# A change to a kernel

A Trainium2 kernel in Tile. Each change is traced through the code before it is run; then its result is given, and at the end why.

## The inputs

From the reference program:

~~~python
D_MODEL = 1024
BATCH = 1
SEQ = 1024
DEPTH = 2
N_MIXERS = 4
GRID_W = 64
EPS = 1e-6
D_FF = 4 * D_MODEL
ROPE_THETA = 10000.0
NA_HEADS = 16
NA_HEAD_DIM = D_MODEL // NA_HEADS
NA_WIN_ROWS = 8
NA_WIN_COLS = 16
NA_Q_ROWS = 2
NA_COL_BLOCK = NA_WIN_COLS
NA_COL_BAND = 2 * NA_WIN_COLS
GDN_HEADS = 8
GDN_DK = D_MODEL // GDN_HEADS
GDN_DV = D_MODEL // GDN_HEADS
GDN_CONV = 5
GDN_CHUNK = 64
MLA_HEADS = 16
MLA_Q_RANK = 3 * D_MODEL // 4
MLA_KV_RANK = D_MODEL // 4
MLA_NOPE = 64
MLA_ROPE = 32
MLA_V = 64
MLA_Q_BLOCK = 128
RET_HEADS = 8
RET_DK = D_MODEL // RET_HEADS
RET_DV = 2 * D_MODEL // RET_HEADS
RET_CHUNK = 128
kernel_name = 'hybrid_bidir_na_gdn_mla_retention'
~~~

The reference program's inputs, by name, type and shape:

~~~text
x: float32 [1, 1024, 1024]
na_norm: float32 [1, 1024]
na_w_qkv: float32 [1, 1024, 3072]
na_rpb: float32 [1, 16, 15, 31]
na_w_o: float32 [1, 1024, 1024]
gdn_norm: float32 [1, 1024]
gdn_w_in: float32 [1, 1024, 4128]
gdn_conv: float32 [1, 3072, 5]
gdn_a_log_f: float32 [1, 8]
gdn_a_log_b: float32 [1, 8]
gdn_dt_bias_f: float32 [1, 8]
gdn_dt_bias_b: float32 [1, 8]
gdn_o_norm: float32 [1, 128]
gdn_w_o: float32 [1, 1024, 1024]
mla_norm: float32 [0, 1024]
mla_w_in: float32 [0, 1024, 1056]
mla_q_norm: float32 [0, 768]
mla_w_uq: float32 [0, 768, 1536]
mla_kv_norm: float32 [0, 256]
mla_w_ukv: float32 [0, 256, 2048]
mla_w_o: float32 [0, 1024, 1024]
ret_norm: float32 [0, 1024]
ret_w_in: float32 [0, 1024, 6144]
ret_gn: float32 [0, 2048]
ret_w_o: float32 [0, 2048, 1024]
mlp_norm: float32 [2, 1024]
mlp_w1: float32 [2, 1024, 4096]
mlp_w2: float32 [2, 4096, 1024]
final_norm: float32 [1024]
~~~

## The kernel

This version passes the check below. Parts that the changes do not touch are left out, as marked.

~~~python
from collections import deque
from contextlib import ExitStack, contextmanager
import concourse.bass as bass
import concourse.tile as tile
from concourse import mybir
from concourse._compat import with_exitstack
FP32 = mybir.dt.float32
F32R = mybir.dt.float32r
AF = mybir.ActivationFunctionType
ALU = mybir.AluOpType
PSUM = bass.MemoryType.PSUM
DRAM = bass.MemoryType.DRAM
P = 128
S = 1024
D = 1024
ND = D // P
NT = S // P
HALF = 512
EPS = 1e-6
class Trunk:
    def __init__(self, ctx, tc, h):
        self.ctx, self.tc, self.nc, self.in_ = ctx, tc, tc.nc, h
        pool = lambda name, **k: ctx.enter_context(tc.tile_pool(name=name, bufs=1, **k))
        self.const = pool("const")
        self.sb = pool("sb")
        self.ps = pool("ps", space=PSUM)
        self.dram = pool("dram", space=DRAM)
        self.wk = self.pw = None
        nc = tc.nc
        c = self.const
        self.ident = c.tile([P, P], FP32, name="ident")
        nc.sync.dma_start(out=self.ident, in_=h["ident"])
        self.ones = c.tile([P, P], FP32, name="ones")
        nc.vector.memset(self.ones, 1.0)
        self.mhalf = c.tile([P, 1], FP32, name="mhalf")
        nc.vector.memset(self.mhalf, -0.5)
        self.phalf = c.tile([P, 1], FP32, name="phalf")
        nc.vector.memset(self.phalf, 0.5)
        self.n = 0
    @contextmanager
    def phase(self, name):
        with self.tc.tile_pool(name=name, bufs=1, reuse_waits="tile") as wk, \
                self.tc.tile_pool(name=name + "_ps", bufs=1, space=PSUM, reuse_waits="tile") as pw:
            self.wk, self.pw = wk, pw
            yield
    def work(self, tag, shape=None, bufs=1, dt=FP32):
        return self.wk.tile(shape or [P, S], dt, tag=tag, name=self.uid(tag), bufs=bufs)
    def bank(self, tag, shape, bufs):
        return self.pw.tile(shape, FP32, tag=tag, name=self.uid(tag), bufs=bufs)
    def uid(self, s):
        self.n += 1
        return f"{s}_{self.n}"
    def big(self, tag, name=None, bufs=1, dt=FP32, shape=None):
        return self.sb.tile(shape or [P, S], dt, tag=tag, name=self.uid(name or tag), bufs=bufs)
    def half(self, tag, bufs=2):
        return (self.wk if tag == "acc" else self.sb).tile([P, HALF], FP32, tag=tag, name=self.uid(tag), bufs=bufs)
    def gain(self, src, tag):
        t = self.const.tile([P, ND], FP32, name=tag)
        self.nc.sync.dma_start(out=t, in_=src.rearrange("(a p) -> p a", p=P))
        return t
    def weight(self, src):
        nc = self.nc
        out = []
        for r0 in range(0, src.shape[0], HALF):
            nk = min(HALF, src.shape[0] - r0) // P
            raw = self.wraw()
            nc.sync.dma_start(out=raw[:, :nk], in_=src[r0:r0 + nk * P].rearrange("(a p) c -> p a c", p=P))
            out += self.split_w(raw, nk)
        return out
    def wraw(self):
        return self.sb.tile([P, 4, P], FP32, tag="wraw", name=self.uid("wraw"), bufs=3)
    def split_w(self, raw, nk=4):
        nc = self.nc
        hi = self.sb.tile([P, 4, P], F32R, tag="whi", name=self.uid("whi"), bufs=3)
        lo = self.sb.tile([P, 4, P], F32R, tag="wlo", name=self.uid("wlo"), bufs=3)
        nc.scalar.copy(out=hi[:, :nk], in_=raw[:, :nk])
        nc.vector.tensor_tensor(out=lo[:, :nk], in0=raw[:, :nk], in1=hi[:, :nk].bitcast(FP32), op=ALU.subtract)
        return [(hi[:, k], lo[:, k]) for k in range(nk)]
    def job(self, w, xs, evac):
        nc = self.nc
        for half in range(2):
            sl = slice(half * HALF, (half + 1) * HALF)
            ps = self.ps.tile([P, HALF], FP32, tag="mm", name=self.uid("mm"), bufs=2)
            n, last = 0, 3 * len(w) - 1
            for (whi, wlo), (xhi, xlo) in zip(w, xs):
                for a, b in ((whi, xhi), (whi, xlo), (wlo, xhi)):
                    nc.tensor.matmul(out=ps, lhsT=a, rhs=b[:, sl], start=n == 0, stop=n == last)
                    n += 1
            evac(half, sl, ps)
    def norm_tile(self, d, gain, st):
        nc = self.nc
        h = self.h[d]
        hi = self.big(f"xhi{d}", dt=F32R)
        lo = self.big(f"xlo{d}", dt=F32R)
        nc.scalar.activation(out=hi, in_=h, func=AF.Copy, scale=gain[:, d:d + 1])
        nc.vector.scalar_tensor_tensor(out=lo, in0=h, scalar=gain[:, d:d + 1], in1=hi.bitcast(FP32),
                                       op0=ALU.mult, op1=ALU.subtract)
        st["x"].append((hi, lo))
        self.sumsq(d, st)
    def sumsq(self, d, st):
# ... lines 101 to 103 left out
        for half in range(2):
            hv = self.h[d][:, half * HALF:(half + 1) * HALF]
            acc = st["acc"][half]
            if d == 0:
                nc.scalar.activation(out=acc, in_=hv, func=AF.Square)
            else:
                sq = self.half("r2")
                nc.scalar.activation(out=sq, in_=hv, func=AF.Square)
                nc.gpsimd.tensor_tensor(out=acc, in0=acc, in1=sq, op=ALU.add)
    def rstd_cols(self, acc):
        nc = self.nc
        ps = self.ps.tile([P, NT], FP32, tag="mm", name=self.uid("mm"), bufs=2)
        for t in range(NT):
            nc.tensor.matmul(out=ps[:, t:t + 1], lhsT=acc[t // 4][:, (t % 4) * P:(t % 4 + 1) * P], rhs=self.ones[:, 0:1],
                             start=True, stop=True)
        r = self.sb.tile([P, NT], FP32, tag="rcol", name=self.uid("rcol"), bufs=2)
        nc.vector.tensor_scalar(out=r, in0=ps, scalar1=1.0 / D, scalar2=EPS, op0=ALU.mult, op1=ALU.add)
        nc.gpsimd.tensor_tensor(out=r, in0=r, in1=self.mhalf.broadcast_to([P, NT]), op=ALU.pow)
        return r
    def norm_end(self, st):
        nc = self.nc
        st["rcol"] = r = self.rstd_cols(st["acc"])
        st["rstd"] = rstd = self.big("rstd")
        for half in range(2):
            ps = self.ps.tile([P, HALF], FP32, tag="mm", name=self.uid("mm"), bufs=2)
            for j in range(4):
                t = half * 4 + j
                nc.tensor.matmul(out=ps[:, j * P:(j + 1) * P], lhsT=r[:, t:t + 1].broadcast_to([P, P]),
                                 rhs=self.ident, start=True, stop=True)
            nc.scalar.copy(out=rstd[:, half * HALF:(half + 1) * HALF], in_=ps)
        return st
    def load_x(self, gain):
# ... lines 136 to 142 left out
        st = {"x": []}
        for d in range(ND):
            h = self.work(f"h{d}")
            for half in range(2):
                ps = self.ps.tile([P, HALF], FP32, tag="mm", name=self.uid("mm"), bufs=2)
# ... lines 148 to 154 left out
        return self.norm_end(st)
    def mlp(self, st, w1, w2, after, reorder=False):
        nc = self.nc
        x, rstd = st["x"], st["rstd"]
        nblk = w1.shape[1] // D
        for b in range(nblk):
            a = []
            for f in range(ND):
                c0 = b * D + f * P
                ahi = self.work(f"ahi{f}", dt=F32R)
                alo = self.work(f"alo{f}", dt=F32R)
                def evac(half, sl, ps):
                    r = self.half("r")
                    q = self.half("r2")
                    nc.vector.scalar_tensor_tensor(out=r, in0=ps, scalar=0.0, in1=rstd[:, sl], op0=ALU.max, op1=ALU.mult)
                    nc.scalar.activation(out=ahi[:, sl], in_=r, func=AF.Square)
                    nc.gpsimd.tensor_tensor(out=q, in0=r, in1=r, op=ALU.mult)
                    nc.vector.tensor_tensor(out=alo[:, sl], in0=q, in1=ahi[:, sl].bitcast(FP32), op=ALU.subtract)
                self.job(self.weight(w1[:, c0:c0 + P]), x, evac)
                a.append((ahi, alo))
            for d in range(ND):
                moved = reorder and b == nblk - 1
                hn = self.big("rstd", name="hseq") if moved else self.h[d]
                def evac(half, sl, ps):
                    h = self.h[d]
                    if moved:
                        v = lambda a: a.rearrange("p (t r c) -> p t r c", r=16, c=8)
                        out = hn.rearrange("p (r t c) -> p t r c", r=16, c=8)[:, 4 * half:4 * half + 4]
                        for t in range(4):
                            nc.vector.tensor_tensor(out=out[:, t], in0=v(ps)[:, t], in1=v(h[:, sl])[:, t], op=ALU.add)
                    else:
                        nc.vector.tensor_tensor(out=h[:, sl], in0=ps, in1=h[:, sl], op=ALU.add)
# ... lines 187 to 196 left out
        for half in range(2):
# ... lines 198 to 208 left out
    def final_end(self, st):
        nc = self.nc
        r = self.rstd_cols(st["acc"])
        for t in range(NT):
            nat = st["nat"][t]
            if t % 2:
                nc.scalar.activation(out=nat, in_=nat, func=AF.Copy, scale=r[:, t:t + 1])
            else:
                nc.vector.tensor_scalar(out=nat, in0=nat, scalar1=r[:, t:t + 1], scalar2=None, op0=ALU.mult)
            nc.sync.dma_start(out=self.out[t * P:(t + 1) * P, :], in_=nat)
    NEG = -1.0e30
    def na_bias_table(self, rpb):
        nc = self.nc
        tab = self.dram.tile([16, 8, 15, 56], FP32, name="natab")
# ... lines 223 to 233 left out
    def na(self, st, wqkv, rpb):
# ... lines 235 to 238 left out
        for cg in range(2):
# ... lines 240 to 249 left out
            for t in range(NT):
                tk = slice(t * P, (t + 1) * P)
                ps = self.ps.tile([P, HALF], FP32, tag="mm", name=self.uid("mm"), bufs=2)
# ... lines 253 to 265 left out
        def load_bias(n):
            for hh in range(2):
                for r in range(16):
                    r0 = min(max(r - 4, 0), 8)
                    d0 = 7 + r0 - r
                    nc.sync.dma_start(out=bias[n % 2 * 2 + hh][r * 8:r * 8 + 8, r0:r0 + 8, :], in_=tab[2 * n + hh, :, d0:d0 + 8, :])
        load_bias(0)
        o = []
        for n in range(8):
            q, k = self.work(f"qk{n % 2 * 2}"), self.work(f"qk{n % 2 * 2 + 1}")
            def evac_q(half, sl, ps):
                nc.vector.scalar_tensor_tensor(out=q[:, sl], in0=ps, scalar=0.125, in1=rstd[:, sl], op0=ALU.mult, op1=ALU.mult)
            def evac_k(half, sl, ps):
                nc.vector.tensor_tensor(out=k[:, sl], in0=ps, in1=rstd[:, sl], op=ALU.mult)
# ... lines 280 to 285 left out
            for t4 in range(2):
                ops = self.bank("o", [P, HALF], 2)
                for t in range(4 * t4, 4 * t4 + 4):
# ... lines 289 to 293 left out
                    for hh in range(2):
# ... lines 295 to 313 left out
                        if hh == 0:
                            nc.scalar.copy(out=pt, in_=tps[:, :w])
                        else:
                            nc.vector.tensor_copy(out=pt, in_=tps[:, :w])
                        pts.append(pt)
                    for j in range(nb):
                        for hh in range(2):
                            c = (2 * n + hh) * 64
                            nc.tensor.matmul(out=ops[64 * hh:64 * hh + 64, (t % 4) * P:(t % 4 + 1) * P],
                                             lhsT=v[b0 + j][:, c:c + 64], rhs=pts[hh][:, j * P:(j + 1) * P],
                                             start=j == 0, stop=j == nb - 1)
                nc.scalar.copy(out=on[:, t4 * HALF:(t4 + 1) * HALF], in_=ops)
        y = []
        for n in range(8):
            hi, lo = self.big(f"xhi{n}", dt=F32R), self.big(f"xlo{n}", dt=F32R)
            nc.scalar.copy(out=hi, in_=o[n])
            nc.vector.tensor_tensor(out=lo, in0=o[n], in1=hi.bitcast(FP32), op=ALU.subtract)
            y.append((hi, lo))
        return y
    def out_proj(self, y, wo, after):
        nc = self.nc
        for d in range(ND):
            def evac(half, sl, ps):
                h = self.h[d]
                nc.vector.tensor_tensor(out=h[:, sl], in0=ps, in1=h[:, sl], op=ALU.add)
            self.job(self.weight(wo[:, d * P:(d + 1) * P]), y, evac)
            after(d)
    def spill(self, d):
        if d == 0:
            self.hs = self.dram.tile([ND, P, S], FP32, tag="hs", name=self.uid("hs"), bufs=1)
        self.nc.sync.dma_start(out=self.hs[d], in_=self.h[d])
    def unspill(self):
        self.h = []
        for d in range(ND):
            h = self.work(f"h{d}")
            self.nc.sync.dma_start(out=h, in_=self.hs[d])
            self.h.append(h)
    def gdn_consts(self):
        nc = self.nc
        self.masks = []
        for i in range(4):
            m = self.wk.tile([P, P], F32R, tag=f"mask{i}", name=self.uid("mask"), bufs=1)
            raw = self.half("r")[:, :P]
            nc.sync.dma_start(out=raw, in_=self.in_["masks"][i])
            nc.scalar.copy(out=m, in_=raw)
            self.masks.append(m)
    def gdn_gates(self, st, w, a_log, dt):
        nc = self.nc
# ... lines 362 to 368 left out
        rstd = st["rstd"]
        def evac(half, sl, ps):
            nc.vector.tensor_tensor(out=bgt[0:32, sl], in0=ps[0:32], in1=rstd[0:32, sl], op=ALU.mult)
        self.job(wt, st["x"], evac)
        nps = self.bank("pa", [P, 8, 2, 2, 8], 2)
        for b in range(8):
# ... lines 375 to 385 left out
        for d in range(2):
            nc.scalar.activation(out=beta[:, d], in_=nps[:, :, 0, d], func=AF.Tanh, scale=0.5)
            nc.vector.tensor_tensor(out=x[:, d], in0=nps[:, :, 1, d], in1=row[:, 0, d].unsqueeze(1).broadcast_to([P, 8, 8]), op=ALU.add)
        nc.vector.tensor_scalar(out=beta, in0=beta, scalar1=1.0, scalar2=0.5, op0=ALU.add, op1=ALU.mult)
        nc.vector.scalar_tensor_tensor(out=e, in0=x, scalar=-1.0, in1=x, op0=ALU.mult, op1=ALU.min)
        nc.scalar.activation(out=e, in_=e, func=AF.Exp)
        nc.vector.tensor_scalar(out=u, in0=e, scalar1=1.0, scalar2=None, op0=ALU.add)
        nc.scalar.activation(out=g, in_=u, func=AF.Ln)
        nc.vector.scalar_tensor_tensor(out=u, in0=u, scalar=-1.0, in1=e, op0=ALU.add, op1=ALU.subtract)
        nc.vector.tensor_tensor(out=g, in0=g, in1=u, op=ALU.subtract)
        nc.vector.scalar_tensor_tensor(out=g, in0=x, scalar=0.0, in1=g, op0=ALU.max, op1=ALU.add)
        for d in range(2):
            nc.vector.scalar_tensor_tensor(out=g[:, d], in0=g[:, d], scalar=-1.0,
                                           in1=row[:, 1, d].unsqueeze(1).broadcast_to([P, 8, 8]), op0=ALU.mult, op1=ALU.mult)
        self.ghi = self.wk.tile(sh, F32R, tag="ghi", name=self.uid("ghi"), bufs=1)
        self.glo = self.work("glo", sh)
        nc.scalar.copy(out=self.ghi, in_=g)
        nc.vector.tensor_tensor(out=self.glo, in0=g, in1=self.ghi.bitcast(FP32), op=ALU.subtract)
        le, ge, gt, lt = [m.bitcast(FP32) for m in self.masks]
        self.eG, self.eK, self.eL = [self.work(t, sh) for t in ("eG", "eK", "eL")]
        for dst, ms in ((self.eG, (le, ge)), (self.eK, (gt, lt)), (self.eL, (self.ones, self.ones))):
            ps = self.bank("pa", sh, 2)
            for d in range(2):
                nc.tensor.matmul(out=ps[:, d], lhsT=ms[d], rhs=g[:, d], start=True, stop=True)
            nc.scalar.activation(out=dst, in_=ps, func=AF.Exp)
    def conv_job(self, jobs, st, w, cw, out):
        nc, rstd = self.nc, st["rstd"]
        xp = self.xps[self.nxp % 2]
        self.nxp += 1
        dst = []
        def evac(half, sl, ps):
            nc.vector.tensor_tensor(out=xp[:, 2 + half * HALF:2 + (half + 1) * HALF], in0=ps, in1=rstd[:, sl], op=ALU.mult)
        def first():
            dst.append(out())
            nc.scalar.activation(out=dst[0], in_=xp[:, 0:S], func=AF.Copy, scale=cw[:, 0:1])
        def tap(t):
            nc.vector.scalar_tensor_tensor(out=dst[0], in0=xp[:, t:t + S], scalar=cw[:, t:t + 1], in1=dst[0], op0=ALU.mult, op1=ALU.add)
        def last():
            nc.scalar.activation(out=dst[0], in_=dst[0], func=AF.Silu)
        jobs.add(w, st["x"], evac, [first] + [lambda t=t: tap(t) for t in range(1, 5)] + [last])
    def qk_jobs(self, jobs, h, hd, st, w, cw):
        def out(i):
            if "qk" not in hd:
                hd["qk"] = self.work("qk", [P, 2, S], 3)
            return hd["qk"][:, i]
        for i, c0 in ((0, D), (1, 0)):
            self.conv_job(jobs, st, w[:, c0 + h * P:c0 + (h + 1) * P], cw[:, c0 // P + h], lambda i=i: out(i))
    def vz_jobs(self, jobs, h, hd, st, w, cw):
        nc, rstd = self.nc, st["rstd"]
        def vt():
            hd["vt"] = self.work("vt")
            return hd["vt"]
        self.conv_job(jobs, st, w[:, 2 * D + h * P:2 * D + (h + 1) * P], cw[:, 16 + h], vt)
        def evac(half, sl, ps):
            if half == 0:
                hd["z"] = self.work("z", bufs=2)
            nc.vector.tensor_tensor(out=hd["z"][:, sl], in0=ps, in1=rstd[:, sl], op=ALU.mult)
        jobs.add(w[:, 3 * D + h * P:3 * D + (h + 1) * P], st["x"], evac,
                 [lambda: nc.scalar.activation(out=hd["z"], in_=hd["z"], func=AF.Silu)])
    def gdn_prep(self, h, hd):
        nc = self.nc
        qk = hd["qk"]
        le, ge, gt, lt = self.masks
        nps = self.bank("pa", [P, 2, 8], 2)
        for i in range(2):
            sqs = []
            for half in range(2):
                sq = self.half("r2")
                nc.scalar.activation(out=sq, in_=qk[:, i, half * HALF:(half + 1) * HALF], func=AF.Square)
                sqs.append(sq)
            yield
            for b in range(8):
                nc.tensor.matmul(out=nps[:, i, b:b + 1], lhsT=sqs[b // 4][:, (b % 4) * P:(b % 4 + 1) * P],
                                 rhs=self.ones[:, 0:1], start=True, stop=True)
        E = self.work("E", [P, 2, 8, P], 2)
        rhs = {}
        def product(i):
            d, bs = i % 2, slice(i // 2 * 4, i // 2 * 4 + 4)
            m = ((le, ge)[d]).bitcast(FP32).unsqueeze(1).broadcast_to([P, 4, P])
            for tag, gg in (("r", self.ghi.bitcast(FP32)), ("r2", self.glo)):
                t = self.sb.tile([P, 4, P], F32R, tag=tag, name=self.uid(tag), bufs=2)
                nc.gpsimd.tensor_tensor(out=t, in0=m, in1=gg[:, d, bs, h:h + 1].broadcast_to([P, 4, P]), op=ALU.mult)
                rhs[i, tag] = t
        product(0)
        nrm, s, vsc = self.work("nrm", [P, 2, 8], 2), self.work("s", [P, 2, 8], 2), self.work("vsc", [P, 8], 2)
        rc = self.work("nq", [P, 8])
        nc.vector.tensor_scalar(out=nrm, in0=nps, scalar1=EPS, scalar2=None, op0=ALU.add)
        nc.vector.reciprocal(out=rc, in_=nrm[:, 0])
        nc.vector.tensor_tensor(out=s, in0=self.beta[:, :, :, h], in1=rc.unsqueeze(1).broadcast_to([P, 2, 8]), op=ALU.mult)
        product(1)
        yield
        yield
        L = self.work("L", [P, 2, 8, P])
        hd.update(nrm=nrm, s=s, vsc=vsc, L=L, A=E)
        def products(b2):
            ps = self.bank("pa", [P, 2, 2, P], 2)
            for j in range(2):
                sl = slice((2 * b2 + j) * P, (2 * b2 + j + 1) * P)
                nc.tensor.matmul(out=ps[:, j], lhsT=qk[:, 0, sl], rhs=qk[:, :, sl], start=True, stop=True)
            return ps
        def scale(b2, ps):
            for d in range(2):
                for j in range(2):
                    b = 2 * b2 + j
                    nc.vector.scalar_tensor_tensor(out=L[:, d, b], in0=ps[:, j, 0], scalar=s[:, d, b:b + 1], in1=E[:, d, b],
                                                   op0=ALU.mult, op1=ALU.mult)
                bs = slice(2 * b2, 2 * b2 + 2)
                nc.vector.tensor_tensor(out=E[:, d, bs], in0=ps[:, :, 1], in1=E[:, d, bs], op=ALU.mult)
        for i in range(4):
            d, bs = i % 2, slice(i // 2 * 4, i // 2 * 4 + 4)
            ps = self.bank("pa", [P, 4, P], 2)
            for j, tag in enumerate(("r", "r2")):
                nc.tensor.matmul(out=ps, lhsT=(gt, lt)[d], rhs=rhs[i, tag], start=j == 0, stop=j == 1)
            if i < 2:
                product(i + 2)
            yield
            nc.scalar.activation(out=E[:, d, bs], in_=ps, func=AF.Exp)
            sg = 1 if d == 0 else -1
            nc.gpsimd.affine_select(out=E[:, d, bs], in_=E[:, d, bs], pattern=[[0, 4], [sg, P]], compare_op=ALU.is_ge,
                                    fill=0.0, base=0, channel_multiplier=-sg)
            yield
            if i % 2:
                for b2 in (i - 1, i):
                    ps = products(b2)
                    yield
                    scale(b2, ps)
                    yield
        ld = self.work("ld", [P, 8, 32])
        dsc = self.dram.tile([2, 8, 4, 32, 32], FP32, tag="dsc", name=self.uid("dsc"), bufs=2)
        for k in range(4):
            r = slice(32 * k, 32 * k + 32)
            nc.vector.transpose(out=ld[r], in_=L[r, 0, :, r])
            nc.sync.dma_start(out=dsc[1, :, k].rearrange("b j i -> j b i"), in_=L[r, 1, :, r])
        nc.sync.dma_start(out=dsc[0].rearrange("b s j i -> (s j) b i"), in_=ld)
        lp = self.work("lp", [P, 32, 32])
        for par in range(2):
            nc.sync.dma_start(out=lp[64 * par:64 * par + 64], in_=dsc.rearrange("d b s j i -> (d b s) j i"))
        xi = self.work("xi", [P, 32, 16])
        tmp = self.work("xt", [P, 136])
# ... lines 525 to 535 left out
        dsr = self.dram.tile([2, 2, 8, 4, 32, 16], FP32, tag="dsr", name=self.uid("dsr"), bufs=2)
        nc.sync.dma_start(out=dsr.rearrange("e d b s j i -> (e d b s) j i"), in_=xi)
        hd["dsr"] = dsr
        yield
    def gdn_levels(self, hd):
        nc = self.nc
        L, Y, X, dsr = hd["L"], self.Y, self.X, hd["dsr"]
        xd, yd = self.work("xd", [P, 2, 8, 32]), self.work("yd", [P, 2, 8, 32])
        xr = self.work("lp", [P, 2, 8, 2, 16])
        for d in range(2):
            for par in range(2):
                nc.sync.dma_start(out=xr[:, d, :, par], in_=dsr[par, d].rearrange("b s j i -> (s j) b i"))
        nc.scalar.copy(out=xd[:, 0].rearrange("p b (m e) -> p b m e", e=2), in_=xr[:, 0].rearrange("p b e m -> p b m e"))
        nc.scalar.copy(out=yd[:, 1].rearrange("p b (m e) -> p b m e", e=2), in_=xr[:, 1].rearrange("p b e m -> p b m e"))
        nc.vector.transpose(out=yd[:, 0].rearrange("p b i -> p (b i)"), in_=xd[:, 0].rearrange("p b i -> p (b i)"))
        nc.vector.transpose(out=xd[:, 1].rearrange("p b i -> p (b i)"), in_=yd[:, 1].rearrange("p b i -> p (b i)"))
        yield
        R = [slice(32 * k, 32 * k + 32) for k in range(4)]
        pairs = ((0, 0, 1), (0, 2, 3), (1, 1, 0), (1, 3, 2))
        pp = self.bank("pa", [P, 8, 32], 2)
        for b in range(8):
            for d, a, z in pairs:
                nc.tensor.matmul(out=pp[R[z], b], lhsT=L[R[a], d, b, R[z]], rhs=xd[R[a], d, b], start=True, stop=True)
            if b % 4 == 3:
                yield
        p1 = self.work("ld", [P, 8, 32])
        nc.vector.tensor_copy(out=p1, in_=pp)
        for k in range(4):
            nc.scalar.copy(out=Y[R[k], :, :, R[k]], in_=yd[R[k], :, :, :])
            d, o = k // 2, k % 2
            nc.vector.tensor_copy(out=X[R[k], :, 32 * o:32 * o + 32], in_=xd[R[k], d])
        yield
        yp = self.bank("pa", [P, 8, 32], 2)
        xps = self.bank("pa", [P, 8, 32], 2)
        for b in range(8):
            for d, z in ((0, 1), (1, 2)):
                nc.tensor.matmul(out=xps[R[z], b], lhsT=yd[R[z], d, b], rhs=p1[R[z], b], start=True, stop=True)
        nc.vector.tensor_scalar(out=X[R[1], :, 0:32], in0=xps[R[1]], scalar1=-1.0, scalar2=None, op0=ALU.mult)
        nc.vector.tensor_scalar(out=X[R[2], :, 32:64], in0=xps[R[2]], scalar1=-1.0, scalar2=None, op0=ALU.mult)
        for b in range(8):
            for d, a, z in pairs:
                nc.tensor.matmul(out=yp[R[a], b], lhsT=p1[R[z], b], rhs=yd[R[z], d, b], start=True, stop=True)
        yield
        for d, a, z in pairs:
            nc.scalar.mul(out=Y[R[a], d, :, R[z]], in_=yp[R[a]], mul=-1.0)
        H = (slice(0, 64), slice(64, 128))
        pp = self.bank("pa", [P, 8, 64], 2)
        for b in range(8):
            for d in range(2):
                a, z = H[d], H[1 - d]
                nc.tensor.matmul(out=pp[z, b], lhsT=L[a, d, b, z], rhs=X[a, b], start=True, stop=True)
        yield
        p2 = self.half("r").rearrange("p (b c) -> p b c", c=64)
        nc.vector.tensor_copy(out=p2, in_=pp)
        yield
        yp = self.bank("pa", [P, 8, 64], 2)
        for b in range(8):
            for d in range(2):
                a, z = H[d], H[1 - d]
                nc.tensor.matmul(out=yp[a, b], lhsT=p2[z, b], rhs=Y[z, d, b, z], start=True, stop=True)
        yield
        for d in range(2):
            nc.scalar.mul(out=Y[H[d], d, :, H[1 - d]], in_=yp[H[d]], mul=-1.0)
    def gdn_scan(self, h, hd, onorm):
        nc = self.nc
        qk, s, A, vt = hd["qk"], hd["s"], hd["A"], hd["vt"]
        kn, vs = self.work("kn", [P, 8, P]), self.work("vs", [P, 8, P])
        for half in range(2):
            hs = slice(half * 4, half * 4 + 4)
            for src in (qk[:, 0], vt):
                ps = self.bank("pa", [P, 4, P], 2)
                for j in range(4):
                    b = half * 4 + j
                    nc.tensor.transpose(out=ps[:, j], in_=src[:, b * P:(b + 1) * P], identity=self.ident)
                yield
                if src is vt:
                    nc.vector.tensor_tensor(out=vs[:, hs], in0=ps, in1=hd["vsc"][:, hs].unsqueeze(2).broadcast_to([P, 4, P]), op=ALU.mult)
                else:
                    nc.scalar.copy(out=kn[:, hs], in_=ps)
        o = self.work("o", [P, 8, P])
        neG = self.work("neG", [P, 2, 8])
        nc.vector.tensor_scalar(out=neG, in0=self.eG[:, :, :, h], scalar1=-1.0, scalar2=None, op0=ALU.mult)
        state = [None, None]
        late = []
        def outputs():
            banks = []
            for t, d, b, vn, S_ in late:
                oo = self.bank("oo", [P, 2, P], 2)
                banks.append(oo)
                nc.tensor.matmul(out=oo[:, 0], lhsT=A[:, d, b], rhs=vn, start=True, stop=True)
                if S_ is not None:
                    nc.tensor.matmul(out=oo[:, 1], lhsT=qk[:, 1, b * P:(b + 1) * P], rhs=S_, start=True, stop=True)
            for oo, (t, d, b, vn, S_) in zip(banks, late):
                yield
                if t < 4:
                    nc.scalar.copy(out=o[:, b], in_=oo[:, 0])
                else:
                    nc.vector.tensor_tensor(out=o[:, b], in0=oo[:, 0], in1=o[:, b], op=ALU.add)
                if S_ is not None:
                    nc.vector.scalar_tensor_tensor(out=o[:, b], in0=oo[:, 1], scalar=self.eG[:, d, b, h:h + 1], in1=o[:, b], op0=ALU.mult, op1=ALU.add)
            late.clear()
        for t in range(8):
            bl = (t, 7 - t)
            ch = [self.bank("ch", [P, 4, P], 2) for _ in range(2)]
            kd, r, vn = [None] * 2, [None] * 2, [None] * 2
            for d in range(2):
                if t:
                    nc.tensor.matmul(out=ch[d][:, 0], lhsT=qk[:, 0, bl[d] * P:(bl[d] + 1) * P], rhs=state[d], start=True, stop=True)
            if t < 7:
                for d in range(2):
                    kd[d] = self.work("kd", [P, P], 2)
                    nc.scalar.activation(out=kd[d], in_=kn[:, bl[d]], func=AF.Copy, scale=self.eK[:, d, bl[d], h:h + 1])
            for d in range(2):
                r[d] = vs[:, bl[d]]
                if t:
                    r[d] = self.work("rr", [P, P], 2)
                    nc.vector.scalar_tensor_tensor(out=r[d], in0=ch[d][:, 0], scalar=neG[:, d, bl[d]:bl[d] + 1], in1=vs[:, bl[d]], op0=ALU.mult, op1=ALU.add)
            out = outputs() if late else iter(())
            next(out, None)
            yield
            for d in range(2):
                nc.tensor.matmul(out=ch[d][:, 1], lhsT=self.Y[:, d, bl[d]], rhs=r[d], start=True, stop=True)
            for d in range(2):
                vn[d] = self.work("vn", [P, P], 2)
                if d:
                    nc.scalar.activation(out=vn[d], in_=ch[d][:, 1], func=AF.Copy, scale=s[:, d, bl[d]:bl[d] + 1])
                else:
                    nc.vector.tensor_scalar(out=vn[d], in0=ch[d][:, 1], scalar1=s[:, d, bl[d]:bl[d] + 1], scalar2=None, op0=ALU.mult)
            next(out, None)
            yield
            old = list(state)
            if t < 7:
                for d in range(2):
                    nc.tensor.matmul(out=ch[d][:, 2], lhsT=kd[d], rhs=vn[d], start=True, stop=True)
                for d in range(2):
                    Sn = self.work(f"S{d}", [P, P], 2)
                    if old[d] is None:
                        nc.scalar.copy(out=Sn, in_=ch[d][:, 2])
                    else:
                        nc.vector.scalar_tensor_tensor(out=Sn, in0=old[d], scalar=self.eL[:, d, bl[d], h:h + 1], in1=ch[d][:, 2], op0=ALU.mult, op1=ALU.add)
                    state[d] = Sn
            for _ in out:
                pass
            yield
            late += [(t, d, bl[d], vn[d], old[d]) for d in range(2)]
        yield from outputs()
        ss, nq = self.work("ss", [P, 8]), self.work("nq", [P, 8])
        for b in range(8):
            jk = self.work("rr", [P, P], 2)
            nc.scalar.activation(out=jk, in_=o[:, b], func=AF.Square, accum_out=ss[:, b:b + 1])
            if b % 2:
                yield
        nc.vector.tensor_scalar(out=nq, in0=hd["nrm"][:, 1], scalar1=P * EPS, scalar2=None, op0=ALU.mult)
        nc.vector.scalar_tensor_tensor(out=ss, in0=ss, scalar=1.0 / P, in1=nq, op0=ALU.mult, op1=ALU.add)
        nc.gpsimd.tensor_tensor(out=ss, in0=ss, in1=self.mhalf.broadcast_to([P, 8]), op=ALU.pow)
        yield
        yield
        nc.vector.tensor_tensor(out=o, in0=o, in1=ss.unsqueeze(2).broadcast_to([P, 8, P]), op=ALU.mult)
        yield
        z = hd["z"]
        for half in range(2):
            ps = self.bank("pa", [P, 4, P], 2)
            for j in range(4):
                nc.tensor.transpose(out=ps[:, j], in_=o[:, half * 4 + j], identity=self.ident)
            yield
            sl = slice(half * HALF, (half + 1) * HALF)
            nc.vector.scalar_tensor_tensor(out=z[:, sl], in0=ps.rearrange("p a b -> p (a b)"), scalar=onorm, in1=z[:, sl], op0=ALU.mult, op1=ALU.mult)
        nc.sync.dma_start(out=self.ys[h], in_=z)
    def gdn(self, st, w, conv, a_log, dt, onorm, wo):
        with self.tc.manual_schedule(engines=ENGINES):
            return self.gdn_body(st, w, conv, a_log, dt, onorm, wo)
    def gdn_body(self, st, w, conv, a_log, dt, onorm, wo):
        nc = self.nc
        cw = self.work("cw", [P, 24, 5])
        nc.sync.dma_start(out=cw, in_=conv.rearrange("(a p) t -> p a t", p=P))
        on = self.work("on", [P, 1])
        nc.sync.dma_start(out=on, in_=onorm.unsqueeze(1))
        self.gdn_consts()
        self.xps = [self.work(f"xp{i}", [P, S + 4]) for i in range(2)]
        self.nxp = 0
        for xp in self.xps:
            nc.vector.memset(xp[:, 0:2], 0.0)
            nc.vector.memset(xp[:, S + 2:S + 4], 0.0)
        self.Y = self.work("Y", [P, 2, 8, P])
        nc.gpsimd.memset(self.Y, 0.0)
        self.X = self.work("X", [P, 8, 64])
        nc.gpsimd.memset(self.X, 0.0)
        self.ys = self.dram.tile([8, P, S], FP32, tag="ys", name=self.uid("ys"), bufs=1)
        heads = [{} for _ in range(8)]
        jobs = Jobs(self)
        qk = lambda h: self.qk_jobs(jobs, h, heads[h], st, w, cw) if h < 8 else None
        vz = lambda h: self.vz_jobs(jobs, h, heads[h], st, w, cw) if h < 8 else None
        self.gdn_gates(st, w[:, 4 * D:4 * D + 32], a_log, dt)
        qk(0)
        jobs.flush()
        qk(1)
        jobs.mix([self.gdn_prep(0, heads[0])], 22)
        vz(0)
        jobs.flush()
        for h in range(8):
            qk(h + 2)
            vz(h + 1)
            chains = [self.gdn_levels(heads[h])]
            if h < 7:
                chains.append(lambda: self.gdn_prep(h + 1, heads[h + 1]))
            chains.append(lambda: self.gdn_scan(h, heads[h], on))
            jobs.mix(chains, 60 if h < 7 else 40)
        out = []
        for h in range(8):
            y = self.xps[h % 2][:, 0:S]
            nc.sync.dma_start(out=y, in_=self.ys[h])
            hi, lo = self.big(f"xhi{h}", dt=F32R), self.big(f"xlo{h}", dt=F32R)
            nc.scalar.copy(out=hi, in_=y)
            nc.vector.tensor_tensor(out=lo, in0=y, in1=hi.bitcast(FP32), op=ALU.subtract)
            out.append((hi, lo))
        return out
ENGINES = {mybir.EngineType.PE, mybir.EngineType.DVE, mybir.EngineType.Activation, mybir.EngineType.Pool}
class Jobs:
    def __init__(self, tr):
        self.tr, self.todo, self.posts, self.n, self.busy = tr, deque(), deque(), 0, False
        self.gen = self.quanta()
    def add(self, w, xs, evac, posts=()):
        self.todo.append({"src": w, "xs": xs, "evac": evac, "posts": list(posts)})
    def load(self, job):
        nc, src = self.tr.nc, job["src"]
        job["raw"], job["w"] = [], []
        for r0 in range(0, src.shape[0], HALF):
            nk = min(HALF, src.shape[0] - r0) // P
            raw = self.tr.wraw()
            nc.sync.dma_start(out=raw[:, :nk], in_=src[r0:r0 + nk * P].rearrange("(a p) c -> p a c", p=P))
            job["raw"].append((raw, nk))
    def split(self, job):
        if job["raw"]:
            job["w"] += self.tr.split_w(*job["raw"].pop(0))
    def quanta(self):
        tr, nc = self.tr, self.tr.nc
        while True:
            if not self.todo:
                self.n += 1
                self.post()
                yield False
                continue
            job = self.todo.popleft()
            self.busy = True
            if "raw" not in job:
                self.load(job)
            while job["raw"]:
                self.split(job)
            w = job["w"]
            nk = len(w)
            nxt = None
            for half in range(2):
                sl = slice(half * HALF, (half + 1) * HALF)
                ps = tr.ps.tile([P, HALF], FP32, tag="mm", name=tr.uid("mm"), bufs=2)
                for k, ((whi, wlo), (xhi, xlo)) in enumerate(zip(w, job["xs"])):
                    self.post()
                    q = half * nk + k
                    if self.todo and nxt is None and q < nk:
                        nxt = self.todo[0]
                        if "raw" not in nxt:
                            self.load(nxt)
                    if nxt and q in (nk // 2 + 1, nk + nk // 2 + 1):
                        self.split(nxt)
                    for i, (a, b) in enumerate(((whi, xhi), (whi, xlo), (wlo, xhi))):
                        nc.tensor.matmul(out=ps, lhsT=a, rhs=b[:, sl], start=k == 0 and i == 0, stop=k == nk - 1 and i == 2)
                    self.n += 1
                    if k < nk - 1:
                        yield True
                self.posts.appendleft((self.n + 1, lambda half=half, sl=sl, ps=ps, job=job: job["evac"](half, sl, ps)))
                if half:
                    self.posts.extend((self.n + 1, f) for f in job["posts"])
                    self.busy = False
                yield True
    def post(self):
        if self.posts and self.posts[0][0] <= self.n:
            self.posts.popleft()[1]()
            return True
        return False
    def step(self):
        return next(self.gen)
    def flush(self):
        while self.step():
            pass
        while self.posts:
            self.posts.popleft()[1]()
    def left(self):
        return sum(2 * (j["src"].shape[0] // P) for j in self.todo)
    def mix(self, chains, steps):
        total, done, i = self.left(), 0, 0
        for c in chains:
            for _ in (c() if callable(c) else c):
                i += 1
                if not self.todo and not self.busy:
                    self.step()
                while done < total * i / steps and self.step():
                    done += 1
        while done < total and self.step():
            done += 1
INS = ["x", "na_norm", "na_w_qkv", "na_rpb", "na_w_o", "gdn_norm", "gdn_w_in", "gdn_conv", "gdn_a_log_f", "gdn_a_log_b",
       "gdn_dt_bias_f", "gdn_dt_bias_b", "gdn_o_norm", "gdn_w_o", "mlp_norm", "mlp_w1", "mlp_w2", "final_norm",
       "ident", "masks"]
def consts():
    import numpy as np
    t = np.arange(P)
    le = t[:, None] <= t[None, :]
    return {"ident": np.eye(P, dtype=np.float32),
            "masks": np.stack([le, le.T, ~le, ~le.T]).astype(np.float32)}
@with_exitstack
def trunk(ctx: ExitStack, tc: tile.TileContext, a: dict, out: bass.AP):
# ... lines 845 to 851 left out
        st = t.load_x(g_na)
    with t.phase("na"):
        y = t.na(st, a["na_w_qkv"][0], a["na_rpb"][0])
    st, fin = {"x": []}, {}
    with t.phase("mlp0"):
        t.unspill()
        t.out_proj(y, a["na_w_o"][0], lambda d: t.norm_tile(d, g_m0, st))
        t.norm_end(st)
        st0, st = st, {"x": []}
        def after(d):
            t.norm_tile(d, g_gdn, st)
            t.spill(d)
        t.mlp(st0, a["mlp_w1"][0], a["mlp_w2"][0], after, reorder=True)
        t.norm_end(st)
    with t.phase("gdn"):
        y = t.gdn(st, a["gdn_w_in"][0], a["gdn_conv"][0], [a["gdn_a_log_f"][0], a["gdn_a_log_b"][0]],
                  [a["gdn_dt_bias_f"][0], a["gdn_dt_bias_b"][0]], a["gdn_o_norm"][0], a["gdn_w_o"][0])
    st = {"x": []}
    with t.phase("mlp1"):
        t.unspill()
        t.out_proj(y, a["gdn_w_o"][0], lambda d: t.norm_tile(d, g_m1, st))
        t.norm_end(st)
        t.mlp(st, a["mlp_w1"][1], a["mlp_w2"][1], lambda d: t.final_tile(d, g_fin, fin))
        t.final_end(fin)
def kernel(**inputs):
    import numpy as np
    import concourse.bacc as bacc
    from concourse.bass_utils import run_bass_kernel_spmd
    nc = bacc.Bacc("TRN2", target_bir_lowering=False, num_devices=1)
    data = {**inputs, **consts()}
    arrays, args = {}, {}
    for name in INS:
        v = np.ascontiguousarray(data[name])
        arrays[f"in_{name}_dram"] = v
        args[name] = nc.dram_tensor(f"in_{name}_dram", v.shape, mybir.dt.from_np(v.dtype), kind="ExternalInput").ap()
    out = nc.dram_tensor("out_0_dram", (1, S, D), FP32, kind="ExternalOutput").ap()
    with tile.TileContext(nc) as tc:
        trunk(tc, args, out[0])
    r = run_bass_kernel_spmd(nc, [arrays], core_ids=[0])
    return r.results[0]["out_0_dram"]
~~~

## The check

Each version is built for the chip and then run in the instruction-level simulator with its race detector on. The run must end, and the outputs must be finite and agree with the reference within bounds. A version can fail by a data race, a semaphore race, a deadlock, NaN or inf, wrong values, a read of memory that it has not written, or a refusal by the build. The simulator fills memory that was never written with NaN and refuses most reads of bytes that still belong to an earlier tile. Tile gives a tile its slot at its first write; tiles of one tag take their slots in the order in which the code first writes them, while other ready work may be reordered; a deadlock over slots is found when the kernel is built.

## Change 1, to the kernel above

~~~diff
--- before.py
+++ after.py
@@ -17,6 +17,8 @@
 NT = S // P
 HALF = 512
 EPS = 1e-6
+STEPS = 62
+PRINT = True
 class Trunk:
     def __init__(self, ctx, tc, h):
         self.ctx, self.tc, self.nc, self.in_ = ctx, tc, tc.nc, h
@@ -442,7 +444,7 @@
             nc.vector.tensor_tensor(out=hd["z"][:, sl], in0=ps, in1=rstd[:, sl], op=ALU.mult)
         jobs.add(w[:, 3 * D + h * P:3 * D + (h + 1) * P], st["x"], evac,
                  [lambda: nc.scalar.activation(out=hd["z"], in_=hd["z"], func=AF.Silu)])
-    def gdn_prep(self, h, hd):
+    def gdn_prep(self, h, hd, jobs):
         nc = self.nc
         qk = hd["qk"]
         le, ge, gt, lt = self.masks
@@ -491,6 +493,7 @@
                                                    op0=ALU.mult, op1=ALU.mult)
                 bs = slice(2 * b2, 2 * b2 + 2)
                 nc.vector.tensor_tensor(out=E[:, d, bs], in0=ps[:, :, 1], in1=E[:, d, bs], op=ALU.mult)
+        jobs.hold = True
         for i in range(4):
             d, bs = i % 2, slice(i // 2 * 4, i // 2 * 4 + 4)
             ps = self.bank("pa", [P, 4, P], 2)
@@ -503,13 +506,13 @@
             sg = 1 if d == 0 else -1
             nc.gpsimd.affine_select(out=E[:, d, bs], in_=E[:, d, bs], pattern=[[0, 4], [sg, P]], compare_op=ALU.is_ge,
                                     fill=0.0, base=0, channel_multiplier=-sg)
+        jobs.hold = False
+        yield
+        for b2 in range(4):
+            ps = products(b2)
             yield
-            if i % 2:
-                for b2 in (i - 1, i):
-                    ps = products(b2)
-                    yield
-                    scale(b2, ps)
-                    yield
+            scale(b2, ps)
+            yield
         ld = self.work("ld", [P, 8, 32])
         dsc = self.dram.tile([2, 8, 4, 32, 32], FP32, tag="dsc", name=self.uid("dsc"), bufs=2)
         for k in range(4):
@@ -596,7 +599,7 @@
         yield
         for d in range(2):
             nc.scalar.mul(out=Y[H[d], d, :, H[1 - d]], in_=yp[H[d]], mul=-1.0)
-    def gdn_scan(self, h, hd, onorm):
+    def gdn_scan(self, h, hd):
         nc = self.nc
         qk, s, A, vt = hd["qk"], hd["s"], hd["A"], hd["vt"]
         kn, vs = self.work("kn", [P, 8, P]), self.work("vs", [P, 8, P])
@@ -679,6 +682,9 @@
             yield
             late += [(t, d, bl[d], vn[d], old[d]) for d in range(2)]
         yield from outputs()
+        hd["o"] = o
+    def gdn_out(self, h, hd, onorm):
+        nc, o = self.nc, hd["o"]
         ss, nq = self.work("ss", [P, 8]), self.work("nq", [P, 8])
         for b in range(8):
             jk = self.work("rr", [P, P], 2)
@@ -729,17 +735,21 @@
         qk(0)
         jobs.flush()
         qk(1)
-        jobs.mix([self.gdn_prep(0, heads[0])], 22)
+        jobs.mix([self.gdn_prep(0, heads[0], jobs)], 22)
         vz(0)
         jobs.flush()
         for h in range(8):
             qk(h + 2)
             vz(h + 1)
-            chains = [self.gdn_levels(heads[h])]
+            first = [self.gdn_levels(heads[h])]
+            if h:
+                first.append(self.gdn_out(h - 1, heads[h - 1], on))
+            chains = [lambda: together(first)]
             if h < 7:
-                chains.append(lambda: self.gdn_prep(h + 1, heads[h + 1]))
-            chains.append(lambda: self.gdn_scan(h, heads[h], on))
-            jobs.mix(chains, 60 if h < 7 else 40)
+                chains.append(lambda: self.gdn_prep(h + 1, heads[h + 1], jobs))
+            chains.append(lambda: self.gdn_scan(h, heads[h]))
+            jobs.mix(chains, STEPS)
+        jobs.mix([self.gdn_out(7, heads[7], on)], 9)
         out = []
         for h in range(8):
             y = self.xps[h % 2][:, 0:S]
@@ -750,9 +760,18 @@
             out.append((hi, lo))
         return out
 ENGINES = {mybir.EngineType.PE, mybir.EngineType.DVE, mybir.EngineType.Activation, mybir.EngineType.Pool}
+def together(gens):
+    gens = list(gens)
+    while gens:
+        for g in list(gens):
+            if next(g, gens) is gens:
+                gens.remove(g)
+            else:
+                yield
 class Jobs:
     def __init__(self, tr):
         self.tr, self.todo, self.posts, self.n, self.busy = tr, deque(), deque(), 0, False
+        self.hold = False
         self.gen = self.quanta()
     def add(self, w, xs, evac, posts=()):
         self.todo.append({"src": w, "xs": xs, "evac": evac, "posts": list(posts)})
@@ -803,14 +822,12 @@
                         yield True
                 self.posts.appendleft((self.n + 1, lambda half=half, sl=sl, ps=ps, job=job: job["evac"](half, sl, ps)))
                 if half:
-                    self.posts.extend((self.n + 1, f) for f in job["posts"])
+                    self.posts.extend((self.n + 1, f, "late") for f in job["posts"])
                     self.busy = False
                 yield True
     def post(self):
-        if self.posts and self.posts[0][0] <= self.n:
+        if self.posts and self.posts[0][0] <= self.n and not (self.hold and len(self.posts[0]) > 2):
             self.posts.popleft()[1]()
-            return True
-        return False
     def step(self):
         return next(self.gen)
     def flush(self):
@@ -829,6 +846,7 @@
                     self.step()
                 while done < total * i / steps and self.step():
                     done += 1
+        if PRINT: print("steps", i, "of", steps, "done", done, total)
         while done < total and self.step():
             done += 1
 INS = ["x", "na_norm", "na_w_qkv", "na_rpb", "na_w_o", "gdn_norm", "gdn_w_in", "gdn_conv", "gdn_a_log_f", "gdn_a_log_b",
~~~

### Trace

1. The diff, hunk by hunk.
- `STEPS = 62` and `PRINT = True` are new constants.
- `gdn_prep` takes `jobs`. It sets `jobs.hold` around the four E blocks and moves all `products`/`scale` calls after them (tags E, L, pa).
- `gdn_scan` ends at `hd["o"] = o`. The rest becomes `gdn_out` (tags ss, nq, rr, o, z, pa).
- `gdn_body` runs `gdn_out(h-1)` interleaved with `gdn_levels(h)`, mixes with `STEPS`, and adds a last mix of `gdn_out(7)`.
- `together` is a round robin over generators.
- `Jobs` gets `hold`. Posts of a finished job are marked "late" and `post` defers them under `hold`. `post` no longer returns a value.
- `mix` prints.

2. `together`: `next(g, gens) is gens` uses the list as sentinel. The generators yield None, so the test is true only at exhaustion, and iteration runs over a copy. `first` is rebound per head but consumed inside the same `mix`. `hd["o"]` is read at the first `next` of `gdn_out(h-1)`, after the previous mix exhausted `gdn_scan(h-1)`. The names resolve.

3. Do the two interleaved chains overfill tag pa (2 slots)? The yields of `gdn_levels` are: after the transposes; two in the first pp; after p1; after yp; after the second pp; after p2; after the last yp. That is 8. `gdn_out` yields 4 (squares), 2, 1 and 2, which is 9.
In the round robin, levels' last yp is written in round 8, and `gdn_out`'s first `ps` in the same round: two live. In round 9 levels reads yp and ends, then `gdn_out` reads its `ps` before it writes the next. In rounds 2 to 7 `gdn_out` holds none, and levels' xps is read before yp is first written. Two slots suffice.

4. Other lifetimes across the longer head.
- nrm (2 bufs): nrm(h-1) is last read in `gdn_out(h-1)`, before prep(h+1) writes nrm(h+1).
- z (2 bufs): z(h+1) reuses z(h-1). Its first write is in the last job of the mix: for h = 1 to 5 at about quantum 58 of 64, for h = 6 at quantum 26 of 32 (about step 49). `gdn_out(h-1)` is emitted within the first 17 steps.
- o, ss, nq and rr are taken in sequence: `gdn_out(h-1)` precedes prep(h+1) and scan(h).

5. The moved `products`: E of both directions and all blocks is complete before `scale(0)`. Each `ps` is read before the next one is taken. L(h+1) is written after levels(h). The arithmetic is unchanged.

6. `hold`: can a held post let xp be overwritten? Evacuations are two-tuples put on the left, so a held late entry never blocks them. The six late posts of a job wait for four prep yields, four to six quanta. The same xp is evacuated again at least 24 quanta later. `flush` ignores `hold`. The values stay right, and the unused return value of `post` costs nothing.

7. vt has one slot: `hd["vt"] = self.work("vt")`. vt(h+1) is first written by the late post `first()` of the v job in mix h. The readers of vt(h) are the transposes in scan(h), `for src in (qk[:, 0], vt)`. Does the write still come after them in the code's order? That depends on step counts.

8. Prep's printed yields now: 2 in the norm loop, 2 more, 4 in the E loop, 1, 8, and 1 at the end, so 18. Before there were 21. Lines 525 to 535 are left out and may add x yields, x >= 0.
Scan's first four yields follow the transposes qk, vt, qk, vt.

9. A middle head, h = 1 to 5: `gdn_out` and levels give 17 steps, prep ends at 35+x, and the last vt transposes are emitted just before step 39+x. The jobs are qk, qk, v, z: 64 quanta over 62 steps. The v job ends at quantum 48. Its evacuation is due at n+1, so it is emitted in quantum 50 and `first()` in quantum 51. Quantum 51 needs 64·i/62 > 50, so i = 49, which is after 39+x for small x. Head 0 has only 8 steps in its first chain and starts scan earlier still.

10. Head 6: `qk(8)` is None, so only v(7) and z(7) remain: 2 jobs, 32 quanta. The v job is now the first. It ends at quantum 16, the second-half evacuation comes in quantum 18, and `first()` in quantum 19. The loop `while done < total * i / steps` reaches quantum 19 when 32·i/62 > 18, so i = 35.
Hold is on only for steps 22 to 25 and does not delay it. The z(6) posts left from mix 5 drain in the surplus steps there or in the first quanta here.
At step 35 prep has at best just finished. Scan(6) has emitted nothing, and its last vt(6) transposes come before step 39+x. A larger x only makes this worse.

11. Count against the passing code: with 60 steps quantum 19 falls at 32·i/60 > 18, so i = 34. Scan began after 8 + 21 + x steps, and its fourth group of transposes was emitted before step 33+x is processed. With x of 0 or 1 the write of vt(7) came just after the last reads. The 9 steps of `gdn_out` in front, less the 3 removed from prep, consume that margin.

12. Does the inverted order resolve itself? `gdn` runs under `manual_schedule` for PE, DVE, Activation and Pool, so the emitted order stands on those engines. The ScalarE write `nc.scalar.activation(out=dst[0], in_=xp[:, 0:S], ...)` of vt(7) needs the only vt slot, released after the last vt(6) transpose.
On PE, scan(6) transposes qk half 0, vt half 0, then qk half 1, each into a pa tile. The third reuses the slot of the first, whose reader is `nc.scalar.copy(out=kn[:, hs], in_=ps)` on ScalarE, queued behind the blocked activation. Under `manual_schedule` both engines keep the emitted order, so neither can step around. The vt half 1 transposes sit behind that third group. ScalarE waits for PE and PE waits for ScalarE.

13. The rest: the final `jobs.mix([...gdn_out(7)...], 9)` has total 0 and is legal. New operands are those of the old code. The print is harmless.

14. Weighing: the pa interleave, z, nrm and `hold` close. The vt slot in head 6 does not: its next tile is first written at step 35, before the old tile's reads at 36 to 39 or later. The build should find the cycle over slots before any value is computed. The forecast is a deadlock.

Verdict before the run: it deadlocks (chance of passing: 5 in 100).

### Result

The version deadlocked.

~~~text
DeadlockException: Deadlock detected!
Tile whi_3764_17723 (needed by I-17725, InstTensorCopy from kernel.py::78) is waiting for a slot of tag 'whi' of pool 'sb' (bufs=3); all of that tag's slots are held by whi_3459_16519, whi_3490_16675, whi_3761_17717.
Tile wraw_3784_17861 (needed by I-17862, InstDMACopy from kernel.py::69) is waiting for a slot of tag 'wraw' of pool 'sb' (bufs=3); all of that tag's slots are held by wraw_3763_17721, wraw_3772_17787, wraw_3775_17793.
Tile vt_3503_16816 (needed by I-16817, InstActivation from kernel.py::422) is waiting for a slot of tag 'vt' of pool 'gdn' (bufs=1); all of that tag's slots are held by vt_3380_16154.
Tile pa_3508_16839 (needed by I-16840, InstMatmult from kernel.py::612) is waiting for a slot of tag 'pa' of pool 'gdn_ps' (bufs=2); all of that tag's slots are held by pa_3506_16823, pa_3507_16829.
If the tiles on a line above must be live at the same time, raise bufs= for their tag or give some of them another tag.
  line 906, in kernel: with tile.TileContext(nc) as tc:
~~~

## Trying a fix

Steps 10 and 12 found it: `vt_3503` waits for the one slot that `vt_3380` holds, and `pa_3508` waits on `pa_3506` and `pa_3507`. The v job must finish later in head 6; queuing z first does that without another slot.

~~~diff
--- before.py
+++ after.py
@@ -438,5 +438,4 @@
             hd["vt"] = self.work("vt")
             return hd["vt"]
-        self.conv_job(jobs, st, w[:, 2 * D + h * P:2 * D + (h + 1) * P], cw[:, 16 + h], vt)
         def evac(half, sl, ps):
             if half == 0:
@@ -445,4 +444,5 @@
         jobs.add(w[:, 3 * D + h * P:3 * D + (h + 1) * P], st["x"], evac,
                  [lambda: nc.scalar.activation(out=hd["z"], in_=hd["z"], func=AF.Silu)])
+        self.conv_job(jobs, st, w[:, 2 * D + h * P:2 * D + (h + 1) * P], cw[:, 16 + h], vt)
     def gdn_prep(self, h, hd, jobs):
         nc = self.nc
~~~

The v job now ends at quantum 32 of 32 in head 6, not before step 62, far behind the vt reads. Leftover posts drain within about eight steps of the next mix, before its scan starts. The new risk is z(7): its first write is quantum 10, at step 18, one step after `gdn_out(5)` ends at 17. That margin is narrow but fixed by printed yields, so a pass is likely. Chance of passing: 88 in 100.

The patched version passed the check.

The run confirms that the order is cured, though not on a chip. One number in the forecast is false: "not before step 62". Quantum 32 needs 32·i/62 > 31, so step 61. The order still rests on the pacing in `mix`. The patch gives up finishing most v convolutions within their own mix; their posts now fall at its end or in the next one. `z(7)` is now only one step behind `gdn_out(5)`, a margin to recheck when yields change.

## Why change 1 failed

The rule is that under `manual_schedule` the emitted order stands on each listed engine, so a tile's first write there must not be emitted ahead of the last use of the tile whose slot it takes if that use, directly or through other waits, depends on work queued behind the write. Emitting the write after that use is the plain way to keep it. Here the order comes only from the pacing in `mix`. The passing kernel had no guard but a margin in head 6: with 60 steps, the last transposes came before step 33 and `first()` at step 34, counted with no left-out yields. The added `gdn_out` steps used it up.

On a chip. The build stops while the instructions are being ordered, so no program exists and nothing reaches a chip.

The trace in hindsight. The forecast was right. Steps 7, 10 and 11 decided it, and they hold.

Step 12 explains only one of the two held `pa` slots, the one that ScalarE reads. The other is read on VectorE, and that read is emitted after `tap(1)`, which falls in quantum 20 at step 37 and itself waits on `first()`.

Steps 8 to 11 rested on the left-out lines through x, and handled it soundly, as a larger x only widens the gap. The printed names suggest x = 0: between the new `vt` tile and the first `pa` tile of the scan there is room for exactly `kn` and `vs`. The patched version passed with the rest of the change in place, which supports the closings of steps 3 to 6, though its job order differs from the one that they counted.

To carry over. When a change adds or removes yields, or alters the step count, in generators interleaved under a manual schedule, recount for each tag whether a tile's first write is still emitted after the last use of the tile whose slot it takes, and where it is not, whether that use depends on anything queued behind the write. Include the heads where fewer jobs are queued, since a job's posts can come at an earlier step there.
